# A change to a kernel

A Trainium2 kernel in Tile for eight cores. Each change is traced through the code before it is run; then its result is given, and at the end why.

## The inputs

From the reference program:

~~~python
D_MODEL = 1024
BATCH = 1
SEQ = 1024
DEPTH = 2
HEAD_DIM = 64
ROPE_THETA = 10000.0
Q_BLOCK = 128
NORM_EPS = 1e-6
NEG_INF = -1e30
BIG = 1e30
NSA_HEADS = 8
NSA_GROUPS = 2
NSA_HPG = NSA_HEADS // NSA_GROUPS
CMP_BLOCK = 32
CMP_STRIDE = 16
SEL_BLOCK = 64
SEL_TOPK = 16
WINDOW = 512
NSA_Q_CHUNK = 64
DIFF_HEADS = 4
DIFF_VDIM = 2 * HEAD_DIM
SB_HEADS = D_MODEL // HEAD_DIM
SB_WIDTH = SB_HEADS * HEAD_DIM
FFN_HIDDEN = -(-(8 * D_MODEL) // (3 * 256)) * 256
NSA_Q_W = NSA_HEADS * HEAD_DIM
NSA_KV_W = NSA_GROUPS * HEAD_DIM
NSA_GATE_W = 3 * NSA_HEADS
DIFF_QK_W = DIFF_HEADS * 2 * HEAD_DIM
DIFF_V_W = DIFF_HEADS * DIFF_VDIM
EVEN_SIZES = (NSA_Q_W, NSA_KV_W, NSA_KV_W, NSA_KV_W, NSA_KV_W, NSA_KV_W, NSA_KV_W,
              NSA_GATE_W, DIFF_QK_W, DIFF_QK_W, DIFF_V_W)
EVEN_IN = sum(EVEN_SIZES)
EVEN_OUT = NSA_HEADS * HEAD_DIM + DIFF_HEADS * DIFF_VDIM
N_EVEN = (DEPTH + 1) // 2
N_ODD = DEPTH // 2
kernel_name = "nsa_diff_stickbreaking_hybrid"
def setup_float32(seed: int = 0) -> dict:
    key = jax.random.key(0)
    ks = jax.random.split(key, 24)
    d = D_MODEL
    return {
        "x": _nrm(ks[0], (BATCH, SEQ, d), 1.0),
        "norm_mix": 1.0 + _nrm(ks[1], (DEPTH, d), 0.02),
        "norm_ffn": 1.0 + _nrm(ks[2], (DEPTH, d), 0.02),
        "norm_final": 1.0 + _nrm(ks[3], (d,), 0.02),
        "even_w_in": _nrm(ks[4], (N_EVEN, d, EVEN_IN), d ** -0.5),
        "even_w_out": _nrm(ks[5], (N_EVEN, EVEN_OUT, d), EVEN_OUT ** -0.5),
        "cmp_pos_k": _nrm(ks[6], (N_EVEN, CMP_BLOCK, HEAD_DIM), 0.3),
        "cmp_w_k": _nrm(ks[7], (N_EVEN, CMP_BLOCK * HEAD_DIM, HEAD_DIM), (CMP_BLOCK * HEAD_DIM) ** -0.5),
        "cmp_pos_v": _nrm(ks[8], (N_EVEN, CMP_BLOCK, HEAD_DIM), 0.3),
        "cmp_w_v": _nrm(ks[9], (N_EVEN, CMP_BLOCK * HEAD_DIM, HEAD_DIM), (CMP_BLOCK * HEAD_DIM) ** -0.5),
        "diff_lq1": _nrm(ks[10], (N_EVEN, HEAD_DIM), 0.1),
        "diff_lk1": _nrm(ks[11], (N_EVEN, HEAD_DIM), 0.1),
        "diff_lq2": _nrm(ks[12], (N_EVEN, HEAD_DIM), 0.1),
        "diff_lk2": _nrm(ks[13], (N_EVEN, HEAD_DIM), 0.1),
        "diff_subln": 1.0 + _nrm(ks[14], (N_EVEN, DIFF_VDIM), 0.02),
        "odd_w_in": _nrm(ks[15], (N_ODD, d, 3 * SB_WIDTH), d ** -0.5),
        "odd_w_out": _nrm(ks[16], (N_ODD, SB_WIDTH, d), SB_WIDTH ** -0.5),
        "ffn_w_gate": _nrm(ks[17], (DEPTH, d, FFN_HIDDEN), d ** -0.5),
        "ffn_w_up": _nrm(ks[18], (DEPTH, d, FFN_HIDDEN), d ** -0.5),
        "ffn_w_down": _nrm(ks[19], (DEPTH, FFN_HIDDEN, d), FFN_HIDDEN ** -0.5),
    }
def setup_float32(seed=0):
    import zlib
    import numpy as np
    out = dict(_drawn_inputs(seed))
    spreads = {}
    factors = {'norm_ffn': 3.044,
     'norm_final': 3.002,
     'cmp_pos_k': 8.0,
     'diff_lq1': 8.0,
     'diff_subln': 4.751}
    for name, (base, spread) in spreads.items():
        noise = np.random.default_rng([zlib.crc32(name.encode()), seed]).standard_normal(out[name].shape)
        drawn = base * np.exp(spread * noise) if base else spread * noise
        out[name] = __import__('jax').numpy.asarray(drawn.astype(out[name].dtype))
    for name, factor in factors.items():
        out[name] = (out[name] * factor).astype(out[name].dtype)
    return out
def setup_inputs():
    return {k: jnp.asarray(v).astype(jnp.bfloat16) for k, v in setup_float32(0).items()}
~~~

## The kernel

This version passes the check below. Parts that the changes do not touch are left out, as marked.

~~~python
import math
import numpy as np
import ml_dtypes
import concourse.bass as bass
from concourse import mybir
from concourse.kernels.custom_comms.mesh import tile_mesh_einops_device
bf = mybir.dt.bfloat16
f32 = mybir.dt.float32
i32 = mybir.dt.int32
AF = mybir.ActivationFunctionType
OP = mybir.AluOpType
AX = mybir.AxisListType
G8 = [list(range(8))]
EPS = 1e-6
NEG = -1e30
NPBF = ml_dtypes.bfloat16
def input_shard_spec():
    A = ("core_a", "core_b", "hbm")
    return {"ffn_w_gate": (None, None, A), "ffn_w_up": (None, None, A)}
def _consts():
    inv = 1.0 / (10000.0 ** (np.arange(0, 64, 2, dtype=np.float64) / 64))
    ang = np.arange(1024, dtype=np.float64)[:, None] * inv[None, :]
    cos = np.tile(np.cos(ang).T, (4, 1))
    sin = np.tile(np.sin(ang).T, (4, 1))
# ... lines 25 to 51 left out
def kernel(tc, ins, outs):
    nc = tc.nc
    V, S, PE, PL, SP = nc.vector, nc.scalar, nc.tensor, nc.gpsimd, nc.sync
# ... lines 55 to 65 left out
    with contextlib.ExitStack() as es:
# ... lines 67 to 69 left out
        sp = es.enter_context(tc.sbuf_pool(name="sp", bufs=2))
        ps = es.enter_context(tc.psum_pool(name="ps", bufs=2))
        pa = es.enter_context(tc.psum_pool(name="pa", bufs=4))
        def big():
            return ps.tile([128, 1024], f32, name="big", tag="big")
        def acc(shape=(128, 512), dt=f32):
            return pa.tile(list(shape), dt, name="acc", tag="acc")
        small = cp.tile([128, 9, 128], bf, name="small")
# ... lines 78 to 80 left out
        xc = sp.tile([128, 1024], bf, name="xc", tag="aw", bufs=4)
        SP.dma_start(out=xc[:], in_=x.rearrange("(h s t) d -> s h t d", h=2, s=8)[bass.ds(pid, 1)].rearrange("o h t d -> (o h) t d"))
        grow = cp.tile([40, 128], bf, name="grow")
# ... lines 84 to 86 left out
        cso = sp.tile([128, 4, 64], bf, name="cso", tag="snd_d")
        SP.dma_start(out=cso[:], in_=cs_d[:].rearrange("p (a s t) -> s p a t", a=4, s=8)[bass.ds(pid, 1)].rearrange("o p a t -> (o p) a t"))
        wkv = [bp.tile([128, 8, 384], bf, name="wkv", tag="b8") for _ in range(2)]
# ... lines 90 to 92 left out
        w_in = wp.tile([128, 8, 323], bf, name="w_in", tag="w11")
        hT = [bp.tile([128, 8, 512], bf, name="hT", tag="b8h") for _ in range(2)]
        kvx = bp.tile([128, 2, 1056], bf, name="kvx", tag="b8h")
        kcv, vsw = kvx[:, 0], kvx[:, 1, 32:1056]
        offs = [(0, pid * 64, 64), (64, 1304 + pid * 64, 64), (128, 1816 + pid * 64, 64), (192, 2328 + dhd * 128, 128), (320, 1280 + pid * 3, 3)]
        cs = cp.tile([128, 2, 1024], bf, name="cs", tag="cs")
# ... lines 99 to 102 left out
        wck_t = bp.tile([128, 32, 64], bf, name="wck", tag="b8")
        cpos = cp.tile([32, 2, 64], bf, name="cpos")
        mask = cp.tile([128, 1536], bf, name="mask", tag="mask")
        cmq = mask[:, 0:512].rearrange("p (i n) -> p i n", n=64)
        cmT = mask[:, 512:1536]
        xo = sp.tile([128, 1024], bf, name="xo", tag="aw", bufs=4)
        lamv = cp.tile([64, 4, 64], bf, name="lamv")
        subg = cp.tile([128, 1], bf, name="subg")
        kk = cp.tile([128, 2, 1024], bf, name="kk")
        ks_a, kw_a = kk[:, 0], kk[:, 1]
        kc_a = cp.tile([128, 64], bf, name="kc_a")
# ... lines 114 to 120 left out
        gate_t = cp.tile([1, 4], bf, name="gate_t")
# ... lines 122 to 138 left out
        PACE = 2
        def pref(out, in_):
            d = SP.dma_start(out=out, in_=in_)
            if len(chain) >= PACE:
                tc.add_manual_dep(d.ins, chain[-PACE].ins.name,
                                  mybir.DependencyInfo(mybir.DependencyClass.Sync, mybir.DependencyReason.DATA), reason="pace")
            chain.append(d)
        def load_wout(src):
            t = cp.tile([128, 8, 1024], bf, name="wout", tag="wout")
            for a in range(4):
                pref(t[:, 2 * a:2 * a + 2], src.rearrange("(k p) d -> p k d", p=128)[:, 2 * a:2 * a + 2])
            return t
        def load_gu(l):
            t = wp.tile([128, 8, 2, 352], bf, name="gu", tag="w11")
            for a, nm in enumerate(("ffn_w_gate", "ffn_w_up")):
                for b in range(2):
                    pref(t[:, 4 * b:4 * b + 4, a, :], ins[nm][l].rearrange("(k p) c -> p k c", p=128)[:, 4 * b:4 * b + 4])
            return t
        def load_wd(l):
            t = cp.tile([128, 8, 3, 1024], bf, name="wd", tag="wd")
            wsrc = ins["ffn_w_down"][l].rearrange("(r c) d -> r c d", c=352)
            for r in range(8):
                for j in range(2):
                    pref(t[:, r, j, :], wsrc[r, j * 128:j * 128 + 128])
            for r in range(0, 8, 2):
                pref(t[0:96, r:r + 2, 2, :], wsrc[r:r + 2, 256:352].rearrange("r p d -> p r d"))
            return t
        gcf = cp.tile([128, 5, 8], f32, name="gcf")
        T = {"now": 0.0, "dve": 0.0, "act": 0.0}
        slots = [0.0, 0.0]
        done = {}
        def use(eng, dur, pe=0.0):
            T[eng] = max(T[eng], T["now"] + pe + 0.15) + dur
            return T[eng]
        def room():
            while min(slots) > T["now"]:
                yield 0, min(slots) - T["now"]
        def hold(t):
            slots[slots.index(min(slots))] = t
        def mark(key, t=None):
            done[key] = T["now"] if t is None else t
        def need(*keys, lat=0.0):
            while not all(k in done for k in keys):
                yield 0, 0.1
            if keys:
                w = max(done[k] for k in keys) + lat - T["now"]
                if w > 0:
                    yield 0, w
        ones_m = cp.tile([128, 128], bf, name="ones_m")
        PL.memset(ones_m[:], 1.0 / 1024)
        nones = cp.tile([128, 128], bf, name="nones")
        PL.memset(nones[:], -1.0)
        zero_w = cp.tile([128, 128], bf, name="zero_w")
        V.memset(zero_w[:], 0.0)
        epsc = cp.tile([128, 1], f32, name="epsc")
        V.memset(epsc[:], EPS)
        LN, EXP, SPL = "natural_log_exp_and_others", "exp_and_others", "softplus"
        loaded = [None]
        def table(name):
            if loaded[0] != name:
                use("act", 1.28)
                S.preload_act_table_set(name)
                loaded[0] = name
        def rsq(y, v, st):
            table(LN)
            S.activation(v, st, AF.Ln, bias=epsc[0:v.shape[0]])
            S.activation(y, v, AF.Exp, scale=-0.5)
        def a2a(dst, src, pattern, stream, **kw):
            tile_mesh_einops_device(tc, dst, src, rearrange=pattern, replica_groups=G8, stream=stream, **kw)
        def gather(hs, h):
            dst = bp.tile([128, 8, 8, 64], bf, name="hg", tag="b8h")
            tile_mesh_einops_device(tc, dst[:], hs, repeat="R p k j -> S p k R j", replica_groups=G8, stream="h%d" % h)
            return dst
        lock = [False]
        def unlocked():
            while lock[0]:
                yield 0, 0.1
        sqj = sp.tile([128, 1024], bf, name="sqj", tag="aw", bufs=4)
        def gcols():
            pg = acc((128, 40), bf)
            PE.transpose(pg[:], grow[:], ident[0:40, 0:40])
            V.tensor_copy(gcf[:].rearrange("p a k -> p (a k)"), pg[:])
        def warm(n):
            p = acc()
            for _ in range(n):
                PE.matmul(p[:], lhsT=zero_w[:], rhs=va[:].rearrange("p a b -> p (a b)")[:, 0:512], start=True, stop=True)
        hTo = sp.tile([128, 8, 128], bf, name="hTo", tag="aw", bufs=4)
        def own_norm():
            ss = sp.tile([128, 1], f32, name="ss", tag="ss")
            S.activation(sqj[:], xc[:], AF.Square, scale=1.0 / 32, accum_out=ss[:])
            y = sp.tile([128, 1], f32, name="v1", tag="v1")
# ... lines 230 to 243 left out
        sA = [sp.tile([128, 8, 2, 64], bf, name="sA", tag="f2") for _ in range(2)]
        sB = [sp.tile([64, 8, 2, 64], bf, name="sB", tag="rv") for _ in range(2)]
        def kv_own():
            cnt = [0]
            def spread(p, dst, r0, x):
                for h in range(2):
                    for g in range(2):
                        o = dst[h][r0:r0 + 64, g * 4:g * 4 + 4, x, :]
                        i = p[g * 64:g * 64 + 64, h * 64:h * 64 + 64].unsqueeze(1).broadcast_to([64, 4, 64])
                        if cnt[0] % 2:
                            V.tensor_copy(o, i)
                        else:
                            S.copy(o, i)
                        cnt[0] += 1
            def proj(c, o):
                p = acc((128, 128))
                for k in range(8):
                    PE.matmul(p[:], lhsT=wkv[c][:, k, o:o + 128], rhs=hTo[:, k], start=k == 0, stop=k == 7)
                return p
            def rot_(p):
                t1 = sp.tile([128, 512], bf, name="t1", tag="t1")
                t2 = sp.tile([128, 512], bf, name="t2", tag="t2")
                V.tensor_tensor(t1[:, 0:128].rearrange("p (h t) -> p h t", h=2), p[:].rearrange("p (h t) -> p h t", h=2), cso[:, 0:2], op=OP.mult)
                V.tensor_tensor(t2[:, 0:128].rearrange("p (h t) -> p h t", h=2), p[:].rearrange("p (h t) -> p h t", h=2), cso[:, 2:4], op=OP.mult)
                return t1, t2
            def rope(tt):
                p2 = acc((128, 128))
                PE.matmul(p2[:], lhsT=ident, rhs=tt[0][:, 0:128], start=True, stop=False)
                PE.matmul(p2[:], lhsT=rot, rhs=tt[1][:, 0:128], start=False, stop=True)
                return p2
            t = rot_(proj(0, 256))
# ... lines 275 to 291 left out
        xT = [cp.tile([128, 8, 64], f32, name="xT%d" % h) for h in range(2)]
        def resid():
            for k2 in range(2):
                po = acc((128, 4, 128), bf)
                for k in range(4):
                    PE.transpose(po[:, k, :], xo[:, (k2 * 4 + k) * 128:(k2 * 4 + k + 1) * 128], ident)
                for h in range(2):
                    S.copy(xT[h][:, k2 * 4:k2 * 4 + 4, :], po[:, :, h * 64:h * 64 + 64])
                yield 0.25, 0
        le = cp.tile([64, 2], f32, name="le")
        nlam = cp.tile([64, 1], f32, name="nlam")
        lam_init = 0.8 - 0.6 * math.exp(-0.3 * 0)
        sgf = cp.tile([128, 1], f32, name="sgf")
        def lambdas():
            lt = sp.tile([64, 2, 64], f32, name="lt", tag="snd_d")
            V.tensor_tensor(lt[:], lamv[:, 0::2, :], lamv[:, 1::2, :], op=OP.mult)
            ls = cp.tile([64, 2], f32, name="ls")
            V.reduce_sum(ls[:], lt[:], axis=AX.X)
            S.activation(le[:], ls[:], AF.Exp)
            V.tensor_tensor(nlam[:], le[:, 1:2], le[:, 0:1], op=OP.subtract)
            V.tensor_scalar(nlam[:], nlam[:], lam_init, None, op0=OP.subtract)
            V.tensor_scalar(sgf[:], subg[:], 1.0 - lam_init, None, op0=OP.mult)
            mark("lam")
        cbias = cp.tile([64, 2], f32, name="cbias")
        def positions():
            pp_ = acc((64, 2, 32), bf)
            for a in range(2):
                PE.transpose(pp_[:, a, :], cpos[:, a, :], ident[0:32, 0:32])
            V.tensor_copy(kvx[0:64, 0, 0:32], pp_[:, 0])
            V.tensor_copy(kvx[64:128, 0, 0:32], pp_[:, 1])
        q_a = cp.tile([128, 1024], bf, name="q_a")
        dq_a = cp.tile([128, 1024], bf, name="dq_a")
        dk_a = cp.tile([128, 1024], bf, name="dk_a")
# ... lines 325 to 327 left out
        va = cp.tile([128, 8, 260], bf, name="va")
        V.memset(va[:], 1.0)
        vs_a, vw_a, dv_a = va[:, :, 0:65], va[:, :, 65:130], va[:, :, 130:259]
        vc_a = cp.tile([64, 65], bf, name="vc_a")
        PL.memset(vc_a[:], 1.0)
        gts = cp.tile([128, 8, 3], f32, name="gts")
        vcT = cp.tile([64, 64], bf, name="vcT")
        cmv = cp.tile([128, 8], f32, name="cmv")
        PL.memset(cmv[:], 1.0)
        PL.memset(cmv[0:31, 0:1], 0.0)
        mcol = cp.tile([128, 8, 4], bf, name="mcol")
        def project0(h):
# ... lines 340 to 344 left out
            t1 = sp.tile([128, 512], bf, name="t1", tag="t1")
            t2 = sp.tile([128, 512], bf, name="t2", tag="t2")
# ... lines 347 to 350 left out
            for k in range(8):
                for a in range(2):
                    PE.matmul(p[a * 64:a * 64 + 64, :], lhsT=w_in[:, k, 128:192], rhs=hs[:, k, a * 256:a * 256 + 256],
                              start=k == 0, stop=k == 7, skip_group_check=True)
            u = sp.tile([128, 2, 256], bf, name="u", tag="at", bufs=3)
            for b in range(2):
# ... lines 357 to 360 left out
            p2 = acc()
            PE.matmul(p2[:], lhsT=ident, rhs=t1[:], start=True, stop=False)
            PE.matmul(p2[:], lhsT=rot, rhs=t2[:], start=False, stop=True)
            S.activation(q_a[0:64, c0:c0 + 512], p2[0:64], AF.Copy, scale=0.125)
            S.activation(dq_a[0:64, c0:c0 + 512], p2[64:128], AF.Copy, scale=0.125)
            yield 0.43
            p2 = acc((128, 256))
            PE.matmul(p2[:], lhsT=ident, rhs=u[:, 0], start=True, stop=False)
            PE.matmul(p2[:], lhsT=rot, rhs=u[:, 1], start=False, stop=True)
            for a in range(2):
                S.copy(dk_a[0:64, c0 + a * 256:c0 + a * 256 + 256], p2[a * 64:a * 64 + 64])
            yield 0.2
        def project_v(h):
            hs = hT[h]
            for t in range(4):
                if t % 2 == 0:
                    p = acc((128, 2, 131))
                for k in range(8):
                    PE.matmul(p[:, t % 2], lhsT=hs[:, k, t * 128:(t + 1) * 128], rhs=w_in[:, k, 192:323], start=k == 0, stop=k == 7)
                if t % 2 == 1:
                    b = h * 4 + t - 1
                    S.copy(va[:, b:b + 2, 130:258], p[:, :, 0:128])
                    S.activation(gts[:, b:b + 2, :], p[:, :, 128:131], AF.Exp, scale=-1.0)
                yield 0.54, 0
            hb = slice(h * 4, h * 4 + 4)
            V.tensor_scalar(gts[:, hb, :], gts[:, hb, :], 1.0, None, op0=OP.add)
            V.reciprocal(gts[:, hb, :], gts[:, hb, :])
            V.tensor_tensor(gts[:, hb, 0:1], gts[:, hb, 0:1], cmv[:, hb].unsqueeze(2), op=OP.mult)
            mark(("dv", h))
            yield 0, 0
        def compress(h):
            pv = acc((128, 4, 128), bf)
            for t in range(4):
                PE.transpose(pv[:, t, :], vsw[:, h * 512 + t * 128:h * 512 + (t + 1) * 128], ident)
            for x_ in range(2):
                V.tensor_copy(va[:, h * 4:h * 4 + 4, x_ * 65:x_ * 65 + 64], pv[:, :, x_ * 64:x_ * 64 + 64])
            yield 0.3, 0
            n0, n1 = (0, 31) if h == 0 else (31, 63)
            nn = n1 - n0
            ex, c0 = (2, 0) if h == 0 else (0, 32 + 31 * 16)
            p = [acc((64, 64)) for _ in range(2)]
            for j in range(32):
                for a in range(2):
                    r = slice(a * 64, a * 64 + 64)
                    PE.matmul(p[a][:, 0:nn + ex], lhsT=wck_t[r, j, :], rhs=kcv[r, c0 + j:c0 + j + 16 * (nn + ex - 1) + 1:16],
                              start=j == 0, stop=j == 31)
            if h == 0:
                for a in range(2):
                    V.tensor_copy(cbias[:, a:a + 1], p[a][:, 0:1])
            for a, dst in enumerate((kc_a, vcT)):
                S.activation(dst[0:64, n0:n1], p[a][:, ex:ex + nn], AF.Identity, bias=cbias[:, a:a + 1])
            yield 1.8, 0.7
            p = acc((64, 64), bf)
            PE.transpose(p[0:n1, :], vcT[:, 0:n1], ident[0:64, 0:64])
            V.tensor_copy(vc_a[0:n1, 0:64], p[0:n1, :])
            mark(("cmp", h))
            yield 0.05, 0
        def maxpass(h):
            def mrow(dst, k0, k1, c0, c1):
                pm = acc()
                for t in range(4):
                    PE.matmul(pm[64:64 + k1 - k0, t * 128:(t + 1) * 128], lhsT=mcol[:, h * 4 + t, k0:k1], rhs=ident, start=True, stop=True)
                S.copy(dst[64:64 + k1 - k0, h * 512:h * 512 + 512], pm[64:64 + k1 - k0, :])
            def one(i, ty, qq, kk, lo):
                qs = slice(i * 128, (i + 1) * 128)
                N = (i + 1 - lo) * 128
                b = big() if N > 512 else acc()
                for c in range(0, N, 512):
                    n = min(512, N - c)
                    last = c + n == N
                    far = ty == 1 and i >= 4 and c == 0
                    PE.matmul(b[:, c:c + n], lhsT=qq[:, qs], rhs=kk[:, lo * 128 + c:lo * 128 + c + n], start=True, stop=not (last or far))
                    if far:
                        PE.matmul(b[:, 0:128], lhsT=ident, rhs=wq, start=False, stop=not last)
                    if last:
                        PE.matmul(b[:, N - 128:N], lhsT=ident, rhs=mq, start=False, stop=True)
                V.reduce_max(mcol[:, i, ty:ty + 1], b[:, 0:N], axis=AX.X)
                pe = N * 0.00052 + 0.08
                fin = use("dve", N / 960 + 0.07, pe)
                if N > 512:
                    hold(fin)
                return pe, 0
            for i in range(h * 4, h * 4 + 4):
                if i >= 4:
                    yield from room()
                yield one(i, 3, dq_a, dk_a, 0)
            for i in range(h * 4, h * 4 + 4):
                if i == h * 4:
                    fd = T["dve"]
                if i >= 4:
                    yield from room()
                yield one(i, 0, q_a, ks_a, 0)
                if i == h * 4 + 1:
                    yield 0, max(0, fd - T["now"])
                    mrow(dq_a, 3, 4, 0, 0)
                    mark(("md", h), use("act", 0.48, 0.3))
                if i >= 4:
                    yield from room()
                yield one(i, 1, q_a, kw_a, max(0, i - 4))
            yield from need(("cmp", h))
            for i in range(h * 4, h * 4 + 4):
                qs = slice(i * 128, (i + 1) * 128)
                nk = 31 if h == 0 else 63
                b = acc((128, 64))
                PE.matmul(b[:, 0:nk], lhsT=q_a[:, qs], rhs=kc_a[:, 0:nk], start=True, stop=False)
                PE.matmul(b[:, 0:nk], lhsT=ident, rhs=cmq[:, i, 0:nk], start=False, stop=True)
                V.reduce_max(mcol[:, i, 2:3], b[:, 0:nk], axis=AX.X)
            fd = use("dve", 0.55, 0.45)
            yield 0.45, max(0, fd - T["now"] - 0.45)
            mrow(q_a, 0, 3, 0, 0)
            mark(("mq", h), use("act", 0.48, 0.3))
            yield 0.3, 0
        def segs(h, win):
            if h == 0:
                return [[(0, 0, 4)], [(1, 1, 4), (3, 3, 4)], [(2, 2, 4)]]
            d = [[(4, 4, 8)], [(5, 5, 8), (7, 7, 8)]]
            if not win:
                return [[(kb, 4, 8)] for kb in range(4)] + d + [[(6, 6, 8)]]
            return [[(3, 4, 8)]] + d + [[(2, 4, 7), (0, 4, 5)], [(1, 4, 6), (6, 6, 8)]]
        def probs(h, ka, kr, qa, win, res):
            pt = bp.tile([128, 3328], bf, name="pt", tag="b8")
            at = {}
            res.append((pt, at))
            bins = segs(h, win)
            col = 0
            for b0 in range(0, len(bins), 2):
                yield from room()
                b = big()
                width = 0
                pe = 0.05
                for bi, bn in enumerate(bins[b0:b0 + 2]):
                    c = bi * 512
                    for (kb, qa0, qb0) in bn:
                        n = (qb0 - qa0) * 128
                        sub = [(kb, mkT)] if kb >= qa0 else []
                        if win and kb + 4 < qb0 and kb + 4 >= qa0:
                            sub.append((kb + 4, wkT))
                        PE.matmul(b[:, c:c + n], lhsT=ka[:, kb * 128:(kb + 1) * 128], rhs=qa[:, qa0 * 128:qb0 * 128],
                                  start=True, stop=not sub)
                        pe += n * 0.00052 + len(sub) * 0.067
                        for si, (qi, m) in enumerate(sub):
                            o = c + (qi - qa0) * 128
                            PE.matmul(b[:, o:o + 128], lhsT=ident, rhs=m, start=False, stop=si == len(sub) - 1)
                        for qi in range(qa0, qb0):
                            at[(kb, qi)] = col + c + (qi - qa0) * 128
                        c += n
                    width = c
                S.activation(pt[:, col:col + width], b[:, 0:width], AF.Exp)
                col += width
                fin = use("act", width * 0.00084 + 0.06, pe)
                hold(fin)
                at["t"] = fin
                yield pe, 0
        def attend(h, res, va_, o):
            pt, at = res[0]
            for ii in range(4):
                i = h * 4 + ii
                kbs = [kb for kb in range(8) if (kb, i) in at]
                for n, kb in enumerate(kbs):
                    c = at[(kb, i)]
                    PE.matmul(o[ii], lhsT=pt[:, c:c + 128], rhs=va_[:, kb, :], start=n == 0, stop=n == len(kbs) - 1)
        def first(g, res):
            for y in g:
                yield y
                if res and "t" in res[0][1]:
                    return
        def ready(res):
            w = res[0][1]["t"] - T["now"]
            if w > 0:
                yield 0, w
        def pass2(h, out):
            hb = slice(h * 4, h * 4 + 4)
            sums = []
            rn = sp.tile([64, 8, 64], bf, name="rn", tag="rn")
            rd = sp.tile([64, 8, 128], bf, name="rd", tag="rd")
            out.extend((rn, rd))
            def gated(ty, o):
                rc = sp.tile([128, 4], f32, name="rcn", tag="rcn")
                V.reciprocal(rc[:], o[:, :, 64])
                V.tensor_tensor(rc[:], rc[:], gts[:, hb, {0: 1, 1: 2, 2: 0}[ty]], op=OP.mult)
                tm = sp.tile([128, 4, 64], f32, name="tm", tag="tm")
                V.tensor_tensor(tm[:], o[:, :, 0:64], rc[:].unsqueeze(2).broadcast_to([128, 4, 64]), op=OP.mult)
                sums.append(tm)
            rD, rS, rW = [], [], []
            yield from need(("md", h))
            yield from probs(h, dk_a, 65, dq_a, False, rD)
            yield from need(("mq", h), ("dv", h))
            g = probs(h, ks_a, 67, q_a, False, rS)
            yield from first(g, rS)
            yield from ready(rD)
            snd_d = sp.tile([128, 4, 128], bf, name="snd_d", tag="snd_d")
            od = [acc((128, 2, 129)) for _ in range(2)]
            attend(h, rD, dv_a, [od[0][:, 0], od[0][:, 1], od[1][:, 0], od[1][:, 1]])
            fin = use("dve", 1.1, 0.67 if h == 0 else 1.75)
            yield 0.67 if h == 0 else 1.75, 0
            for a in range(2):
                rc = sp.tile([128, 2], f32, name="rcd", tag="rcd")
                V.reciprocal(rc[:], od[a][:, :, 128])
                V.tensor_tensor(snd_d[:, 2 * a:2 * a + 2, :], od[a][:, :, 0:128], rc[:].unsqueeze(2).broadcast_to([128, 2, 128]), op=OP.mult)
            a2a(rd[:], snd_d[:], "R (S t) b f -> S (b t) R f", "h%d" % h)
            mark(("rd", h), fin)
            yield from g
            yield from need(("cmp", 1))
            g = probs(h, kw_a, 67, q_a, True, rW)
            yield from first(g, rW)
            yield from ready(rS)
            o = acc((128, 4, 65))
            attend(h, rS, vs_a, [o[:, t, :] for t in range(4)])
            use("dve", 0.75, 0.34 if h == 0 else 0.9)
            yield 0.34 if h == 0 else 0.9, 0
            gated(0, o)
            yield from g
            nk = 31 if h == 0 else 63
            yield from room()
            b = big()
            PE.matmul(b[0:nk, 0:512], lhsT=kc_a[:, 0:nk], rhs=q_a[:, h * 512:h * 512 + 512], start=True, stop=False)
            PE.matmul(b[0:nk, 0:512], lhsT=ident[:, 0:nk], rhs=cmT[:, h * 512:h * 512 + 512], start=False, stop=True)
            pc = sp.tile([64, 512], bf, name="pc", tag="t1")
            S.activation(pc[0:nk, :], b[0:nk, 0:512], AF.Exp)
            fin = use("act", 0.48, 0.53)
            hold(fin)
            yield 0.53, max(0, fin - T["now"] - 0.53)
            o = acc((128, 4, 65))
            attend(h, rW, vw_a, [o[:, t, :] for t in range(4)])
            o2 = acc((128, 4, 65))
            for t in range(4):
                PE.matmul(o2[:, t, :], lhsT=pc[0:nk, t * 128:(t + 1) * 128], rhs=vc_a[0:nk, :], start=True, stop=True)
            fin = use("dve", 2.4, 0.4 if h == 0 else 0.9)
            yield 0.4 if h == 0 else 0.9, 0
            gated(1, o)
            V.tensor_tensor(sums[1][:], sums[0][:], sums[1][:], op=OP.add)
            gated(2, o2)
            snd_n = sp.tile([128, 4, 64], bf, name="snd_n", tag="hs")
            V.tensor_tensor(snd_n[:], sums[1][:], sums[2][:], op=OP.add)
            a2a(rn[:], snd_n[:], "R (S t) b f -> S (b t) R f", "h%d" % h)
            mark(("rn", h), fin)
            yield 0, 0
        def post_diff(h, rd, out):
            yield from need(("rd", h), "lam", lat=1.2)
            use("dve", 0.66)
            d = sp.tile([64, 4, 128], f32, name="dd", tag="f2")
            V.scalar_tensor_tensor(d[:], rd[:, 1::2, :], nlam[:, 0:1], rd[:, 0::2, :], op0=OP.mult, op1=OP.add)
            ss = sp.tile([64, 4], f32, name="dss", tag="dss")
            y = sp.tile([64, 4], f32, name="dsy", tag="dsy")
            dn = sp.tile([64, 4, 128], bf, name="dn", tag="dn", bufs=1)
            yield 0, 0.8
            use("act", 1.55)
            for a in range(4):
                S.activation(dn[:, a, :], d[:, a, :], AF.Square, scale=1.0 / math.sqrt(128.0), accum_out=ss[:, a:a + 1])
            rsq(y[:], ss[:], ss[:])
            yield 0, max(0, T["act"] - T["now"])
            use("dve", 0.6)
            V.tensor_tensor(dn[:], d[:], y[:].unsqueeze(2).broadcast_to([64, 4, 128]), op=OP.mult)
            yield 0, max(0, T["dve"] - T["now"])
            out.append(dn)
        def post0(h, rcv, wout, after=None):
            yield from need(("rn", h), lat=1.4)
            rn, rd, dn = rcv
            po = acc((128, 8, 64), bf)
            for k in range(4):
                PE.transpose(po[:, 4 + k, :], dn[:, k, :], ident[0:64, 0:64])
            for k in range(4):
                PE.transpose(po[:, k, :], rn[:, 2 * k:2 * k + 2, :].rearrange("p a b -> p (a b)"), ident[0:64, 0:64])
            oT = sp.tile([128, 8, 64], bf, name="oT", tag="oT")
            S.copy(oT[:, 0:4], po[:, 0:4])
            V.tensor_scalar(oT[:, 4:8], po[:, 4:8], sgf[:, 0:1], None, op0=OP.mult)
            yield 0.4, 0.5
            yield from proj_out(h, oT, wout, 1, after)
        def add_norm(h, mm, out, gi, scale=1.0, mm2=None, after=None):
            sq = sp.tile([128, 8, 64], bf, name="nsq", tag="oT")
            pp = []
            if mm2 is not None:
                for c in range(2):
                    pp.append(acc((128, 4, 64)))
                    yield from mm(pp[c], c)
            xg = sp.tile([128, 8, 64], f32, name="xg", tag="xg", bufs=1)
            for c in range(2):
                cc = slice(c * 4, c * 4 + 4)
                if mm2 is None:
                    pp.append(acc((128, 4, 64)))
                    yield from mm(pp[c], c)
                else:
                    yield from mm2(pp[c], c)
                V.scalar_tensor_tensor(xT[h][:, cc], pp[c][:], scale, xT[h][:, cc], op0=OP.mult, op1=OP.add)
                S.activation(sq[:, cc], xT[h][:, cc], AF.Square)
                V.tensor_tensor(xg[:, cc], xT[h][:, cc], gcf[:, gi, cc].unsqueeze(2).broadcast_to([128, 4, 64]), op=OP.mult)
            use("dve", 0.7)
            use("act", 0.35)
            yield 0, 1.0
            yield from unlocked()
            table(LN)
            st = acc((128, 64))
            for k in range(8):
                PE.matmul(st[:], lhsT=ones_m[:], rhs=sq[:, k, :], start=k == 0, stop=k == 7)
            yield 0.3, 0
            v = sp.tile([128, 64], f32, name="nv", tag="nv")
            y = sp.tile([128, 64], f32, name="rs_y", tag="rs_y64")
            rsq(y[:], v[:], st[:])
            if after is not None:
                table(after)
            for c in range(2):
                cc = slice(c * 4, c * 4 + 4)
                V.tensor_tensor(out[:, cc], xg[:, cc], y[:].unsqueeze(1).broadcast_to([128, 4, 64]), op=OP.mult)
            fin = max(use("act", 0.4), use("dve", 0.7) + 0.45)
            fins.append(fin)
            yield 0, 0
        fins = []
        def proj_out(h, oT, wout, gi, after=None, keys=()):
            def mm(p, c):
                for f in range(4):
                    for k in range(8):
                        PE.matmul(p[:, f, :], lhsT=wout[:, k, (c * 4 + f) * 128:(c * 4 + f + 1) * 128], rhs=oT[:, k, :], start=k == 0, stop=k == 7)
                    yield 0.27, 0
            hs = sp.tile([128, 8, 64], bf, name="hs", tag="hs")
            yield from add_norm(h, mm, hs, gi, after=after)
            yield from need(*keys)
            hgs[gi, h] = gather(hs[:], h)
            mark(("hg", gi, h), fins[-1])
            yield 0, 0
        HT = [(0, 128), (128, 128), (256, 96)]
        def ffn_up(l, h):
            yield from need(("hg", 2 * l + 1, h), lat=3.7)
            yield from need(("gu", l))
            gu = ws["gu", l]
            hg = hgs[2 * l + 1, h]
            rv = sp.tile([128, 8, 3, 64], bf, name="rv", tag="rv")
            rvs[l, h] = rv
            for j, (o, M) in enumerate(HT):
                pp = [acc(), acc()]
                for a in range(2):
                    for k in range(8):
                        PE.matmul(pp[a][0:M], lhsT=gu[:, k, a, o:o + M], rhs=hg[:, k], start=k == 0, stop=k == 7)
                        if k % 4 == 3:
                            yield 1.05, 0
                pg, pu = pp
                at = sp.tile([128, 512], bf, name="at", tag="at", bufs=3)
                sg = sp.tile([128, 512], f32, name="sg", tag="f2")
                yield from unlocked()
                table(EXP)
                use("act", 0.48)
                T["dve"] = max(T["dve"], T["act"] + 0.15)
                use("dve", 1.35)
                S.activation(sg[0:M], pg[0:M], AF.Tanh, scale=0.5)
                V.scalar_tensor_tensor(sg[0:M], sg[0:M], 1.0, pg[0:M], op0=OP.add, op1=OP.mult)
                V.tensor_tensor(at[0:M, :], sg[0:M], pu[0:M], op=OP.mult)
                a2a(rv[0:M, :, j, :], at[0:M, :].rearrange("p (s t) -> p s t", t=64), "R p S t -> S p R t", "h%d" % h)
            mark(("up", l, h), T["dve"])
            yield 0, 0
        def ffn_down(l, h, after=None):
            yield from need(("up", l, h), lat=1.3)
            yield from need(("wd", l))
            wd = ws["wd", l]
            rv = rvs[l, h]
            def part(p, c, js):
                for j in js:
                    M = HT[j][1]
                    for f in range(4):
                        for r in range(8):
                            PE.matmul(p[:, f, :], lhsT=wd[0:M, r, j, (c * 4 + f) * 128:(c * 4 + f + 1) * 128], rhs=rv[0:M, r, j, :],
                                      start=False, stop=j == 2 and r == 7, skip_group_check=True)
                        if f % 2:
                            yield 0.53, 0
            def mm(p, c):
                PE.matmul(p[:].rearrange("p a b -> p (a b)"), lhsT=zero_w[:], rhs=small[:, 0:2].rearrange("p a b -> p (a b)"),
                          start=True, stop=False, skip_group_check=True)
                yield from part(p, c, (0, 1))
            def mm2(p, c):
                yield from part(p, c, (2,))
            hs = sp.tile([128, 8, 64], bf, name="hs", tag="hs")
            yield from add_norm(h, mm, hs, 2 * l + 2, 0.5, mm2, after)
            if l == 0:
                hgs[2, h] = gather(hs[:], h)
                mark(("hg", 2, h), fins[-1])
                yield 0, 0
            else:
                yield from finish(h, hs)
        def finish(h, fin):
            od = outs[0][0].rearrange("(h b s t) d -> h b t s d", h=2, s=8, t=16)
            fo_t = sp.tile([128, 1024], bf, name="fo", tag="aw", bufs=4)
            fo = fo_t[0:64]
            for c in range(2):
                pf = acc((64, 4, 128), bf)
                for k in range(4):
                    PE.transpose(pf[:, k, :], fin[:, c * 4 + k, :], ident)
                S.copy(fo[:, c * 512:(c + 1) * 512], pf[:].rearrange("p a b -> p (a b)"))
                fr = bp.tile([64, 8, 512], bf, name="fr", tag="b8")
                tile_mesh_einops_device(tc, fr[:], fo[:, c * 512:(c + 1) * 512], repeat="R p f -> S p R f", replica_groups=G8, stream="h%d" % h)
                for b in range(4):
                    SP.dma_start(out=od[h, b][:, :, c * 512:(c + 1) * 512], in_=fr[b * 16:(b + 1) * 16])
                yield 0.3, 0
        qkT = cp.tile([128, 2, 1024], bf, name="qkT", tag="cs")
        qT, kT = qkT[:, 0], qkT[:, 1]
        v1 = cp.tile([128, 8, 128], bf, name="v1t", tag="mask")
        def project1(h):
            yield from need(("hg", 2, h), "oin", lat=3.7)
            hg = hgs[2, h]
            oin = ws["oin"]
            c0 = h * 512
            for a in range(3):
                p = acc()
                for k in range(8):
                    PE.matmul(p[:], lhsT=oin[:, k, a * 128:(a + 1) * 128],
                              rhs=hg[:, k].rearrange("p r (b t) -> p b r t", t=16), start=k == 0, stop=k == 7)
                if a == 0:
                    S.activation(qT[:, c0:c0 + 512], p[:], AF.Copy, scale=0.125)
                elif a == 1:
                    V.tensor_copy(kT[:, c0:c0 + 512], p[:])
                else:
                    vt = sp.tile([128, 512], bf, name="vt", tag="t1")
                    S.copy(vt[:], p[:])
                    pv = acc((128, 4, 128), bf)
                    for t in range(4):
                        PE.transpose(pv[:, t, :], vt[:, t * 128:(t + 1) * 128], ident)
                    V.tensor_copy(v1[:, h * 4:h * 4 + 4, :], pv[:])
                yield 2.1, 0
        def stick1(h, st):
            q0, q1 = h * 4, h * 4 + 4
            nb = q1
            yield from need(("rn", 1))
            lock[0] = True
            lr = [bp.tile([128, 4, 2, 512], bf, name="lr", tag="b8") for _ in range((nb + 3) // 4)]
            rng = lambda kb: max(kb, q0)
            for kb in range(nb):
                qa0 = rng(kb)
                n = (q1 - qa0) * 128
                yield from room()
                b = big()
                for e in range(2):
                    PE.matmul(b[:, e * 512:e * 512 + n], lhsT=kT[e * 64:e * 64 + 64, kb * 128:(kb + 1) * 128],
                              rhs=qT[e * 64:e * 64 + 64, qa0 * 128:q1 * 128], start=True, stop=True)
                L = lr[kb // 4][:, kb % 4, :, 512 - n:512]
                table(SPL)
                S.activation(L, b[:].rearrange("p (e n) -> p e n", e=2)[:, :, 0:n], AF.Softplus)
                if kb >= q0:
                    d = lr[kb // 4][:, kb % 4, :, 512 - n:512 - n + 128]
                    V.tensor_tensor(d, d, s01.unsqueeze(1).broadcast_to([128, 2, 128]), op=OP.mult)
                pe = n * 0.0006
                hold(use("act", n * 0.00168 + 0.06, pe))
                yield pe, 0
            st.append(lr)
            lock[0] = False
        def stick2(h, st):
            lr = st[0]
            q0, q1 = h * 4, h * 4 + 4
            nb = q1
            rng = lambda kb: max(kb, q0)
            if loaded[0] == SPL:
                table(EXP)
            o = acc()
            PE.matmul(o[:], lhsT=zero_w[:], rhs=lr[0][:, 0, 0, :], start=True, stop=False, skip_group_check=True)
            R = None
            pend = None
            def weigh(kb, a, n):
                for e in range(2):
                    PE.matmul(o[e * 64:e * 64 + 64, 512 - n:512], lhsT=v1[:, kb, e * 64:e * 64 + 64], rhs=a[:, e, 512 - n:512],
                              start=False, stop=kb == 0, skip_group_check=True)
            for kb in range(nb - 1, -1, -1):
                qa0 = rng(kb)
                n = (q1 - qa0) * 128
                yield from room()
                b = big()
                nr = (q1 - rng(kb + 1)) * 128 if kb + 1 < nb else 0
                L = lr[kb // 4][:, kb % 4]
                for e in range(2):
                    PE.matmul(b[:, e * 512:e * 512 + n], lhsT=kT[e * 64:e * 64 + 64, kb * 128:(kb + 1) * 128],
                              rhs=qT[e * 64:e * 64 + 64, qa0 * 128:q1 * 128], start=True, stop=False)
                for e in range(2):
                    PE.matmul(b[:, e * 512:e * 512 + n], lhsT=tri, rhs=L[:, e, 512 - n:512], start=False, stop=nr == 0 and kb < q0)
                    if kb >= q0:
                        PE.matmul(b[:, e * 512:e * 512 + 128], lhsT=ident, rhs=skT, start=False, stop=nr == 0)
                    if nr:
                        PE.matmul(b[:, e * 512 + n - nr:e * 512 + n], lhsT=nones[:], rhs=R[:, e, 512 - nr:512], start=False, stop=True)
                if pend:
                    weigh(*pend)
                a = sp.tile([128, 2, 512], bf, name="aw", tag="aw", bufs=4)
                S.activation(a[:, :, 512 - n:512], b[:].rearrange("p (e n) -> p e n", e=2)[:, :, 0:n], AF.Exp)
                pend = (kb, a, n)
                if kb > 0:
                    if nr == 0:
                        R = L
                    else:
                        Rn = sp.tile([128, 2, 512], bf, name="Rs", tag="aw", bufs=4)
                        V.tensor_tensor(Rn[:, :, 512 - nr:512], R[:, :, 512 - nr:512], L[:, :, 512 - nr:512], op=OP.add)
                        if n > nr:
                            V.tensor_copy(Rn[:, :, 512 - n:512 - nr], L[:, :, 512 - n:512 - nr])
                        R = Rn
                pe = n * 0.0026 + 0.1
                fin = use("act", n * 0.00168 + 0.06, pe)
                hold(fin)
                yield pe, 0
            yield 0, max(0, fin - T["now"])
            weigh(*pend)
            fin = use("dve", 0.6, 0.55)
            yield 0.55, 0
            snd = sp.tile([128, 8, 4, 16], bf, name="snd1", tag="snd_d")
            V.tensor_copy(snd[:].rearrange("p s b t -> p b s t"), o[:].rearrange("p (b s t) -> p b s t", s=8, t=16))
            r = sp.tile([128, 8, 64], bf, name="r1", tag="rd")
            a2a(r[:], snd[:].rearrange("p s b t -> p s (b t)"), "R p S t -> S p R t", "h%d" % h)
            r1[h] = r
            mark(("r1", h), fin)
            yield 0, 0
        def seq(*gens):
            for g in gens:
                yield from g
        def mix(*gens):
            q = [[0.0, g] for g in gens]
            while q:
                e = next((z for z in q if z[0] <= T["now"]), None) or min(q, key=lambda z: z[0])
                T["now"] = max(T["now"], e[0])
                try:
                    pe, lat = next(e[1])
                    T["now"] += pe
                    e[0] = T["now"] + lat
                except StopIteration:
                    q.remove(e)
        def after_(keys, lat, f, *args):
            yield from need(*keys, lat=lat)
            yield from f(*[a() if callable(a) else a for a in args])
        def run(*gens):
            for g in gens:
                for _ in g:
                    pass
        ET = mybir.EngineType
        es.enter_context(tc.manual_schedule(engines={ET.PE, ET.DVE, ET.Activation, ET.Pool, ET.SP}))
        table(LN)
        warm(9)
        gcols()
        warm(1)
        own_norm()
        late_loads()
        kv_own()
        SP.dma_start(out=gate_t[:, 2:4], in_=kvx[0:1, 1, 1054:1056])
        wout0 = load_wout(ins["even_w_out"][0])
        gu0 = load_gu(0)
        wd0 = load_wd(0)
        rcv = [[], []]
        hgs, rvs, r1, ws = {}, {}, {}, {("gu", 0): gu0, ("wd", 0): wd0}
        mark(("gu", 0))
        mark(("wd", 0))
        def gate(t):
            SP.dma_start(out=gate_t[:, 3:4], in_=t[0:1, 7, 7, 63:64])
        run(project0(0), project0(1))
        st = [[], []]
        def loader():
            yield from need(("dv", 1))
            oin = wp.tile([128, 8, 384], bf, name="oin", tag="w11")
            for a in range(3):
                chain.append(SP.dma_start(out=oin[:, :, a * 128:(a + 1) * 128], in_=oin_d[:, :, bass.ds(a * 1024 + pid * 128, 128)]))
            ws["oin"] = oin
            mark("oin")
            yield from need(("hg", 1, 1))
            gate(hgs[1, 1])
            ws["wout"] = load_wout(ins["odd_w_out"][0])
            yield from need(("up", 0, 1))
            ws["gu", 1] = load_gu(1)
            mark(("gu", 1))
            yield from need(("hg", 2, 1))
            gate(hgs[2, 1])
            ws["wd", 1] = load_wd(1)
            mark(("wd", 1))
        def lam_gen():
            lambdas()
            yield 0, 0
        def pos_gen():
            positions()
            yield 0.1, 0
        mix(loader(),
            seq(after_([("rd", 0)], 1.2, post_diff, 0, lambda: rcv[0][1], lambda: rcv[0]), post0(0, rcv[0], wout0)),
            seq(after_([("rd", 1)], 1.2, post_diff, 1, lambda: rcv[1][1], lambda: rcv[1]), post0(1, rcv[1], wout0)),
            seq(maxpass(0), maxpass(1)),
            seq(pass2(0, rcv[0]), pass2(1, rcv[1])),
            seq(pos_gen(), compress(0), project_v(0), compress(1), lam_gen(), project_v(1), resid()),
            ffn_down(0, 0),
            ffn_down(0, 1),
            seq(ffn_up(0, 0), ffn_up(0, 1)),
            after_([("r1", 0)], 1.5, proj_out, 0, lambda: r1[0], lambda: ws["wout"], 3, None, [("up", 0, 1)]),
            after_([("r1", 1)], 1.5, proj_out, 1, lambda: r1[1], lambda: ws["wout"], 3),
            seq(project1(0), stick1(0, st[0]), stick2(0, st[0])),
            seq(project1(1), stick1(1, st[1]), stick2(1, st[1])),
            ffn_down(1, 0),
            ffn_down(1, 1),
            seq(ffn_up(1, 0), ffn_up(1, 1)))
~~~

## The check

Each version is built for the chip and then run in the instruction-level simulator with its race detector on. The run must end, and the outputs must be finite and agree with the reference within bounds. A version can fail by a data race, a semaphore race, a deadlock, NaN or inf, wrong values, a read of memory that it has not written, or a refusal by the build. The simulator fills memory that was never written with NaN and refuses most reads of bytes that still belong to an earlier tile. Tile gives a tile its slot at its first write; tiles of one tag take their slots in the order in which the code first writes them, while other ready work may be reordered; a deadlock over slots is found when the kernel is built.

## Change 1, to the kernel above

~~~diff
--- before.py
+++ after.py
@@ -633,6 +633,9 @@
                 for c in range(2):
                     pp.append(acc((128, 4, 64)))
                     yield from mm(pp[c], c)
+            while nlock[0]:
+                yield 0, 0.1
+            nlock[0] = True
             xg = sp.tile([128, 8, 64], f32, name="xg", tag="xg", bufs=1)
             for c in range(2):
                 cc = slice(c * 4, c * 4 + 4)
@@ -663,8 +666,10 @@
                 V.tensor_tensor(out[:, cc], xg[:, cc], y[:].unsqueeze(1).broadcast_to([128, 4, 64]), op=OP.mult)
             fin = max(use("act", 0.4), use("dve", 0.7) + 0.45)
             fins.append(fin)
+            nlock[0] = False
             yield 0, 0
         fins = []
+        nlock = [False]
         def proj_out(h, oT, wout, gi, after=None, keys=()):
             def mm(p, c):
                 for f in range(4):
@@ -733,6 +738,7 @@
                 mark(("hg", 2, h), fins[-1])
                 yield 0, 0
             else:
+                yield 0, max(0, fins[-1] - T["now"])
                 yield from finish(h, hs)
         def finish(h, fin):
             od = outs[0][0].rearrange("(h b s t) d -> h b t s d", h=2, s=8, t=16)
@@ -927,15 +933,15 @@
         mix(loader(),
             seq(after_([("rd", 0)], 1.2, post_diff, 0, lambda: rcv[0][1], lambda: rcv[0]), post0(0, rcv[0], wout0)),
             seq(after_([("rd", 1)], 1.2, post_diff, 1, lambda: rcv[1][1], lambda: rcv[1]), post0(1, rcv[1], wout0)),
+            seq(pass2(0, rcv[0]), pass2(1, rcv[1])),
             seq(maxpass(0), maxpass(1)),
-            seq(pass2(0, rcv[0]), pass2(1, rcv[1])),
             seq(pos_gen(), compress(0), project_v(0), compress(1), lam_gen(), project_v(1), resid()),
             ffn_down(0, 0),
-            ffn_down(0, 1),
             seq(ffn_up(0, 0), ffn_up(0, 1)),
             after_([("r1", 0)], 1.5, proj_out, 0, lambda: r1[0], lambda: ws["wout"], 3, None, [("up", 0, 1)]),
             after_([("r1", 1)], 1.5, proj_out, 1, lambda: r1[1], lambda: ws["wout"], 3),
             seq(project1(0), stick1(0, st[0]), stick2(0, st[0])),
+            ffn_down(0, 1),
             seq(project1(1), stick1(1, st[1]), stick2(1, st[1])),
             ffn_down(1, 0),
             ffn_down(1, 1),
~~~

### Trace

1. Diff, in order:
 - `add_norm`: spins on `nlock[0]`, then sets it before `xg` (tag "xg", bufs=1). With `mm2`, both "acc" tiles are filled before the spin.
 - End of `add_norm`: clears the flag.
 - `nlock = [False]` beside `fins`.
 - `ffn_down`, last layer: a timed yield before `finish`.
 - `mix`: `pass2` is listed before `maxpass`; `ffn_down(0, 1)` moves behind the first stick sequence. No shape, index or semaphore changes.

2. Name and atomicity. `nlock` is assigned after the `def`, but generators run only from `mix`, far below, so the closure finds it. Between the loop's exit and `nlock[0] = True` there is no yield; two generators cannot both pass.

3. Can the spin run for ever while the build traces the code? Besides two timed yields, a holder yields in `mm` or `mm2` (finite loops) and in `unlocked()`. The latter needs `lock[0]` False. `stick1` takes that lock only after `need(("rn", 1))`; afterwards it yields only in `room()` and `yield pe, 0`, both time based, and ends with `lock[0] = False`. It never reads `nlock`. `mix` moves `T["now"]` to the smallest ready time when nothing is ready, so each 0.1 spin advances. The holder therefore always reaches `nlock[0] = False`.

4. What does the flag do for "xg"? There is one slot: A writes xg on DVE, and A's last read is the `out[:, cc]` multiply, also on DVE. If B's xg write were traced between them, the in-order DVE would wait on its own later instruction. With the flag, A's final multiply is issued before B's first xg write. That cycle is closed.

5. PSUM "acc", 4 slots of one bank. Does a waiting `ffn_down` pin too many? It holds pp[0] and pp[1], and their `mm2` matmuls come later on PE.
 - Holder is `proj_out`: pp[0], then pp[1], total 4. Its `st` comes after both `scalar_tensor_tensor` reads, so two slots return.
 - Two `ffn_down`: 2 + 2, then the holder's pair drains through `mm2` and DVE before `st`.
 - `ffn_up(0, 1)` beside `ffn_down(0, 0)`: 2 + 2. `ffn_down(0, 1)` starts only after ("up", 0, 1), so no third pair joins.
 - `ffn_down(0, 1)`, now lower in priority, beside `stick2(0)`: o is 1, the pair is 2, leaving one. `project1(0)` needs p plus pv, but precedes o in its sequence.
 - A waiting `proj_out` has mm2 None, so it has written no acc tile yet.
No fifth long-lived tile appears.

6. Tag "oT", bufs=2. `nsq` is created early but takes its slot at its first write, inside the flag. Could oT(0), a waiting oT(1) and nsq collide? nsq's c=0 write would wait for c=1 matmuls of the holder, which need no ACT result from nsq. Post0(1) also waits on ("rn", 1), a whole `pass2(1)` later than `post0(0)`. An overlap looks remote, though no line forbids it.

7. Priority swap: does `pass2` read before its writers are traced? dq_a's max row: `need(("md", h))`. q_a rows and gates: `need(("mq", h), ("dv", h))`. vs/vw columns, kc_a and vc_a: `need(("cmp", 1))`, set at the end of `compress(1)`. nlam and sgf: "lam". Each is named. For od, `attend` on dv_a comes after dv.

8. xT has no mark: `resid()` runs after `project_v(1)`, while `post0(0)` needs ("rn", 0), with lat 1.4, and "lam". Could `add_norm` read xT first? After cmp 1, `pass2(0)` still runs rW probs, two attends and a 2.4 DVE charge, then 1.4, post0's 0.9 and the c=0 matmuls at 1.08: over 6 units. `project_v(1)` plus `resid` need about 2.7 of PE. `maxpass(1)` is held by `room()` at about 1.1 of DVE per 0.6 of PE, so PE has gaps. The margin is smaller than before but positive by this estimate.

9. `finish` yield: `fins[-1]` may belong to another norm, which only shifts time. hs ("hs", 2 slots) stays live until the transposes. A third norm would have to pass the flag and its own matmuls first, beyond that delay.

10. Moved `ffn_down(0, 1)`: its inputs stay guarded by ("up", 0, 1) and ("wd", 0); hg(2,1) is marked before `project1(1)`. The pool of tag "b8h" is set in omitted lines, so its count is unseen. `project0`, `late_loads` and `kv_own` are untouched.

11. Forecast: no fault is established. The riskiest access is the xg rewrite, closed by `nlock[0] = True` before it and the clear after the final multiply. Residual risk lies in xT's unmarked order and in slot waits under the new order. A pass is expected.

Verdict before the run: it passes the check (chance of passing: 75 in 100).

### Result

The version passed the check.

## Why change 1 passed

A near version deadlocked:

~~~text
concourse.bass_interp.DeadlockException: Deadlock detected!
Tile xg_2265 (needed by I-2301, InstTensorTensor from kernel.py::646) is waiting for a slot of tag 'xg' (without tag= or offset=, a tile's tag is its name) of pool 'sp' (bufs=1); all of that tag's slots are held by xg_2171.
If the tiles on a line above must be live at the same time, raise bufs= for their tag or give some of them another tag.
Core 0, ins I-2335, InstTensorScalarPtr from kernel.py::644 deadlocked waiting for instruction I-2301, InstTensorTensor from kernel.py::646 to start in instruction I-2335
[cut]
~~~

From that version to this one:

~~~diff
--- before.py
+++ after.py
@@ -634,4 +634,7 @@
                     pp.append(acc((128, 4, 64)))
                     yield from mm(pp[c], c)
+            while nlock[0]:
+                yield 0, 0.1
+            nlock[0] = True
             xg = sp.tile([128, 8, 64], f32, name="xg", tag="xg", bufs=1)
             for c in range(2):
@@ -664,6 +667,8 @@
             fin = max(use("act", 0.4), use("dve", 0.7) + 0.45)
             fins.append(fin)
+            nlock[0] = False
             yield 0, 0
         fins = []
+        nlock = [False]
         def proj_out(h, oT, wout, gi, after=None, keys=()):
             def mm(p, c):
~~~

The most fragile place is `xg = sp.tile([128, 8, 64], f32, name="xg", tag="xg", bufs=1)`: one slot, written in the `c` loop and read last by `V.tensor_tensor(out[:, cc], xg[:, cc], y[:]...)`, with yields between. The kernel runs under `tc.manual_schedule` with DVE among its engines, so DVE keeps the traced order.

Without the flag, `mix` can trace a second norm's xg write between the first norm's xg write and its final multiply. That write then waits for a slot whose release stands behind it on DVE. The near version's message shows this: `xg_2265`, needed by I-2301 (InstTensorTensor), waits while `xg_2171` holds the only slot of `bufs=1`, and a later DVE-type instruction, I-2335, is stuck behind I-2301.

The lines that differ are the spin on `nlock[0]`, `nlock[0] = True` before xg, `nlock[0] = False` after the last multiply, and `nlock = [False]` beside `fins`. No yield separates the spin's exit from the set, so one generator holds the flag. The rule comes from the message and the code: with one slot and in-order DVE, the earlier tile's last read must be traced before the next tile's first write. The holder always reaches the clear, because `stick1` never reads `nlock` and ends with `lock[0] = False`.

On a chip. No chip run of this version is shown, and a pass in the simulator leaves that open.

The trace in hindsight. The forecast was right. Step 4 decided it: it named the single xg slot and the in-order DVE cycle, which fit the near version's message, and the flag that closes it, which the pass bears out; step 3 closed the spin itself.

Step 5 holds for the norms. The printed `need` lines chain the norms of one h one behind another, through "hg", "up" and "r1", so at most two norms are open at once and no third pair joins; the holder's pair is released after its DVE reads, before `st`.

False in step 2: "generators run only from `mix`". `run(project0(0), project0(1))` drives two of them before `mix`. The conclusion stands, because `add_norm` is reached only from `mix`, after `nlock = [False]`.

Steps 6 and 8 rest on estimated times, not on a line; the pass settles both doubts for this schedule. Step 10 left the "b8h" pool's count open, as its line is left out; the pass settles that too.

To carry over. When generators that yield share a tag with `bufs=1` under a manual schedule, check that the earlier tile's last access is traced before any other generator's first write, and that whoever holds the guarding flag can always reach its clear.
